# A change to a kernel

A Trainium2 kernel in Tile for eight cores. Each change is traced through the code before it is run; then its result is given, and at the end why.

## The inputs

From the reference program:

~~~python
D_MODEL = 1024
BATCH = 1
SEQ = 2048
DEPTH = 1
PLE_DIM = 256
D_MIX_SSD = D_MODEL
D_MIX_CONV = D_MODEL
D_MIX = D_MIX_SSD + D_MIX_CONV
SSD_HEAD_DIM = 64
SSD_HEADS = D_MIX_SSD // SSD_HEAD_DIM
SSD_GROUPS = 2
HEADS_PER_GROUP = SSD_HEADS // SSD_GROUPS
D_STATE = 64
SSD_CONV_W = 4
CHUNK = 128
SSD_CONV_DIM = D_MIX_SSD + 2 * SSD_GROUPS * D_STATE
SC_CONV_W = 3
IN_SPLITS = [SSD_CONV_DIM, SSD_HEADS, D_MIX_SSD, D_MIX_CONV, D_MIX_CONV, D_MIX_CONV, D_MIX_CONV]
IN_COLS = sum(IN_SPLITS)
EPS = 1e-6
kernel_name = "hybrid_ssd_shortconv_parallel_heads"
_drawn_inputs = setup_float32
def setup_float32(seed: int = 0) -> dict:
    key = jax.random.key(0)
    ks = jax.random.split(key, 16)
    f32 = jnp.float32
    x = jax.random.normal(ks[0], (BATCH, SEQ, D_MODEL), f32)
    p = jax.random.normal(ks[1], (DEPTH, BATCH, SEQ, PLE_DIM), f32)
    norm_pre = 1.0 + 0.05 * jax.random.normal(ks[2], (DEPTH, D_MODEL), f32)
    norm_post = 1.0 + 0.05 * jax.random.normal(ks[3], (DEPTH, D_MODEL), f32)
    w_in = jax.random.normal(ks[4], (DEPTH, D_MODEL, IN_COLS), f32) * D_MODEL ** -0.5
    ssd_conv_w = jax.random.normal(ks[5], (DEPTH, SSD_CONV_W, SSD_CONV_DIM), f32) * SSD_CONV_W ** -0.5
    ssd_conv_b = 0.02 * jax.random.normal(ks[6], (DEPTH, SSD_CONV_DIM), f32)
    dt0 = jnp.exp(jax.random.uniform(ks[7], (DEPTH, SSD_HEADS), f32,
                                     math.log(1e-3), math.log(1e-1)))
    dt_bias = dt0 + jnp.log(-jnp.expm1(-dt0))
    a_log = jnp.log(jax.random.uniform(ks[8], (DEPTH, SSD_HEADS), f32, 1.0, 16.0))
    d_skip = 1.0 + 0.05 * jax.random.normal(ks[9], (DEPTH, SSD_HEADS), f32)
    ssd_norm = 1.0 + 0.05 * jax.random.normal(ks[10], (DEPTH, D_MIX_SSD), f32)
    sc_conv_w = jax.random.normal(ks[11], (DEPTH, SC_CONV_W, D_MIX_CONV), f32) * SC_CONV_W ** -0.5
    w_out = jax.random.normal(ks[12], (DEPTH, D_MIX, D_MODEL), f32) * D_MIX ** -0.5
    w_ple_gate = jax.random.normal(ks[13], (DEPTH, D_MODEL, D_MODEL), f32) * D_MODEL ** -0.5
    w_ple_proj = jax.random.normal(ks[14], (DEPTH, PLE_DIM, D_MODEL), f32) * (0.5 * PLE_DIM ** -0.5)
    return {"x": x, "p": p, "norm_pre": norm_pre, "norm_post": norm_post, "w_in": w_in,
            "ssd_conv_w": ssd_conv_w, "ssd_conv_b": ssd_conv_b, "dt_bias": dt_bias,
            "a_log": a_log, "d_skip": d_skip, "ssd_norm": ssd_norm, "sc_conv_w": sc_conv_w,
            "w_out": w_out, "w_ple_gate": w_ple_gate, "w_ple_proj": w_ple_proj}
def setup_float32(seed=0):
    import zlib
    import numpy as np
    out = dict(_drawn_inputs(seed))
    spreads = {}
    factors = {'ssd_conv_b': 3.442}
    for name, (base, spread) in spreads.items():
        noise = np.random.default_rng([zlib.crc32(name.encode()), seed]).standard_normal(out[name].shape)
        drawn = base * np.exp(spread * noise) if base else spread * noise
        out[name] = __import__('jax').numpy.asarray(drawn.astype(out[name].dtype))
    for name, factor in factors.items():
        out[name] = (out[name] * factor).astype(out[name].dtype)
    return out
def setup_inputs():
    return {k: jnp.asarray(v).astype(jnp.bfloat16) for k, v in setup_float32(0).items()}
~~~

## The kernel

This version passes the check below.

~~~python
import numpy as np
import concourse.bass as bass
import concourse.tile as tile
from concourse import mybir
from concourse.libnrt import PhysicalAddress, get_fabric, logical_to_physical_core_id
_CORES = 8
BF = mybir.dt.bfloat16
F32 = mybir.dt.float32
ACTF = mybir.ActivationFunctionType
ALU = mybir.AluOpType
L = 256
HALO = 4
LX = L + HALO
D = 1024
KT = D // 128
EPS = 1e-6
C_XS, C_B, C_C, C_DT, C_Z, C_H, C_SB, C_SC, C_ZS = 0, 1024, 1152, 1280, 1296, 2320, 3344, 4368, 5392
def input_shard_spec():
    eight = ("core_a", "core_b", "hbm")
    return {"p": (None, None, eight, None)}
def kernel(tc: tile.TileContext, ins: dict, outs: list) -> None:
    nc = tc.nc
    V, A, G, PE, SP = nc.vector, nc.scalar, nc.gpsimd, nc.tensor, nc.sync
    groups = [list(range(_CORES))]
    out = outs[0]
    x_in = ins["x"][0]
    p_in = ins["p"][0, 0]
    w_in = ins["w_in"][0].rearrange("(k p) c -> p k c", p=128)
    w_out = ins["w_out"][0].rearrange("(k p) c -> p k c", p=128)
    w_gate = ins["w_ple_gate"][0].rearrange("(k p) c -> p k c", p=128)
    w_proj = ins["w_ple_proj"][0].rearrange("(k p) c -> p k c", p=128)
    sel = np.zeros((64, 16, 128), np.float32)
    sel2 = np.zeros((64, 8, 128), np.float32)
    for h in range(16):
        for base in (0, 32):
            sel[base + h, h, :] = 1.0
            sel2[base + h, h % 8, 64 * (h // 8):64 * (h // 8) + 64] = 1.0
    import ml_dtypes
    bf = ml_dtypes.bfloat16
    sel_d = nc.inline_tensor(np.concatenate([sel.reshape(64, -1), sel2.reshape(64, -1)], 1).astype(bf), name="selc")
    tri = (np.arange(128)[None, :] >= np.arange(128)[:, None]).astype(np.float32)
    cb_np = np.concatenate([tri, np.eye(128, dtype=np.float32), np.full((128, 128), 1.0 / 512, np.float32)], 1)
    cbf_d = nc.inline_tensor(cb_np.astype(bf), name="cbfc")
    pid_sp = nc.sync.partition_id()
    pid_v = nc.vector.partition_id()
    from contextlib import ExitStack
    with ExitStack() as es:
        pool = es.enter_context(tc.sbuf_pool(name="main", bufs=1))
        wpool = es.enter_context(tc.sbuf_pool(name="wst", bufs=8))
        work = es.enter_context(tc.sbuf_pool(name="work", bufs=3))
        pj = es.enter_context(tc.psum_pool(name="pj", bufs=4))
        tp = es.enter_context(tc.psum_pool(name="tp", bufs=2))
        sp = es.enter_context(tc.psum_pool(name="sp", bufs=2))
        ET = mybir.EngineType
        es.enter_context(tc.manual_schedule(engines={ET.PE, ET.Activation, ET.DVE, ET.Pool, ET.SP}))
        xt = pool.tile([128, 2, D], BF, name="xt")
        xh = pool.tile([HALO, D], BF, name="xh")
        for c in range(2):
            SP.dma_start(out=xt[:, c, :], in_=x_in[bass.ds(pid_sp * L + c * 128, 128), :])
        SP.dma_start(out=xh[:], in_=x_in[bass.ds((pid_sp * L + (2048 - HALO)) % 2048, HALO), :])
        cbf = pool.tile([128, 384], BF, name="cbf")
        A.dma_start(out=cbf[:], in_=cbf_d[:, :])
        triu, identb, ones512 = cbf[:, 0:128], cbf[:, 128:256], cbf[:, 256:384]
        rowv = lambda name: ins[name][0].rearrange("(t p) -> t p", p=128)
        kv = lambda name: ins[name][0].rearrange("k (t p) -> (k t) p", p=128)
        pn = pool.tile([8, 128], BF, name="pn")
        A.dma_start(out=pn[:], in_=rowv("norm_pre"))
        hb = pool.tile([16, 2], BF, name="hb")
        G.dma_start(out=hb[:, 0:1], in_=ins["dt_bias"][0].rearrange("(h o) -> h o", o=1))
        G.dma_start(out=hb[:, 1:2], in_=ins["a_log"][0].rearrange("(h o) -> h o", o=1))
        praw = pool.tile([50, 128], BF, name="praw")
        A.dma_start(out=praw[0:40, :], in_=kv("ssd_conv_w"))
        A.dma_start(out=praw[40:50, :], in_=rowv("ssd_conv_b"))
        selt = pool.tile([128, 24, 128], BF, name="selt")
        praw2 = pool.tile([40, 128], BF, name="praw2")
        dsk = pool.tile([40, 2], BF, name="dsk")
        G.dma_start(out=praw2[0:8, :], in_=rowv("ssd_norm"))
        G.dma_start(out=praw2[8:32, :], in_=kv("sc_conv_w"))
        G.dma_start(out=dsk[32:40, :], in_=ins["d_skip"][0].rearrange("(t q) -> t q", q=2))
        pt = pool.tile([128, 2, 256], BF, name="pt")
        npost = pool.tile([128, D], BF, name="npost")
        def wload(c0, n, name):
            t = wpool.tile([128, KT, 512], BF, name=name, tag="w")
            SP.dma_start(out=t[:, :, 0:n], in_=w_in[:, :, c0:c0 + n])
            return t
        def wload4(src, i, name):
            t = wpool.tile([128, 4, D], BF, name=name, tag="w")
            SP.dma_start(out=t[:], in_=src[:, 4 * i:4 * i + 4, :])
            return t
        wB = wload(C_B, 272, "wB")
        SP.dma_start(out=selt[0:64], in_=sel_d[:, :].rearrange("k (h m) -> k h m", m=128))
        wxs, wz = [None, None], [None, None]
        for i in range(2):
            wxs[i] = wload(C_XS + 512 * i, 512, "wxs")
            wz[i] = wload(C_Z + 512 * i, 512, "wz")
        wh, wc, wb, wzs = ([None, None] for _ in range(4))
        def sc_loads(i):
            wh[i] = wload(C_H + 512 * i, 512, "wh")
            wc[i] = wload(C_SC + 512 * i, 512, "wc")
            if i == 1:
                SP.dma_start(out=gap[:], in_=snd[0:1, 0:1])
            wb[i] = wload(C_SB + 512 * i, 512, "wb")
            wzs[i] = wload(C_ZS + 512 * i, 512, "wzs")
        sc_loads(0)
        SP.dma_start(out=pt[:], in_=p_in.rearrange("(c p) d -> p c d", p=128))
        SP.dma_start(out=npost[:], in_=ins["norm_post"][0].partition_broadcast(128))
        warm = pool.tile([128, 512], BF, name="warm", tag="xdd")
        nhalf = pool.tile([128, 1], F32, name="nhalf")
        hmask = pool.tile([128, 8], F32, name="hmask")
        onesf = pool.tile([128, 128], F32, name="onesf")
        epst = pool.tile([128, 1], F32, name="epst")
        identf = pool.tile([128, 128], F32, name="identf")
        TR = pool.tile([80, L], F32, name="TR")
        cs2 = pool.tile([128, L], BF, name="cs2")
        V.memset(warm[:], 0.0)
        G.memset(nhalf[:], -0.5)
        V.memset(hmask[:], 1.0)
        V.memset(hmask[:, 0:1], 0.0)
        V.memset(onesf[:], 1.0)
        V.memset(epst[:], EPS)
        V.memset(TR[:], 0.0)
        V.memset(cs2[:], 0.0)
        V.memset(selt[64:128], 0.0)
        wps = pj.tile([128, 512], F32, name="warm_ps", tag="pj")
        def warm_up(n, w=512):
            for i in range(n):
                PE.matmul(out=wps[:, 0:w], lhsT=warm[:, 0:128], rhs=warm[:, 0:w], start=True, stop=True)
        warm_up(7)
        par0 = pool.tile([128, 8], F32, name="par0")
        npre_b = par0[:]
        pp_ps = sp.tile([128, 8], BF, name="pp_ps", tag="sp")
        PE.transpose(out=pp_ps[:], in_=pn[:], identity=identb[0:8, 0:8])
        hbf = pool.tile([16, 4], F32, name="hbf")
        xrT = pool.tile([128, KT, LX], BF, name="xrT", tag="xn")
        xnT = pool.tile([128, KT, LX], BF, name="xnT")
        scr = pool.tile([128, 2048], F32, name="scr", tag="E")
        RB, pB, pC = (scr[:, i * LX:(i + 1) * LX] for i in range(3))
        dg = scr[:, 1024:1280].rearrange("p (c l) -> p c l", c=2)
        dth = scr[0:16, 1280:1536]
        zs = pool.tile([128, 8, L], BF, name="zs")
        st = pool.tile([128, 16], F32, name="st")
        sqj = zs[:].rearrange("p a b -> p (a b)")
        def rstd_sum(dst, s0, s1):
            V.tensor_scalar(out=dst, in0=s0, scalar1=s1, scalar2=D * EPS, op0=ALU.add, op1=ALU.add)
            G.tensor_tensor(out=dst, in0=dst, in1=nhalf[0:dst.shape[0], :], op=ALU.pow)
        V.tensor_copy(out=identf[:], in_=identb)
        V.tensor_scalar(out=par0[:], in0=pp_ps[:], scalar1=float(D) ** 0.5, scalar2=None, op0=ALU.mult)
        def squares(c):
            V.scalar_tensor_tensor(out=sqj[:, 0:512], in0=xt[:, c, 0:512], scalar=1.0, in1=xt[:, c, 0:512], op0=ALU.mult, op1=ALU.mult, accum_out=st[:, 2 * c:2 * c + 1])
            A.activation(out=sqj[:, 512:D], in_=xt[:, c, 512:D], func=ACTF.Square, accum_out=st[:, 2 * c + 1:2 * c + 2])
        def xtr(c):
            pr = []
            for h, pl in enumerate((tp, sp)):
                ps = pl.tile([128, 4, 128], BF, name="xT_ps", tag="tp" if h == 0 else "sp")
                for k in range(4 * h, 4 + 4 * h):
                    PE.transpose(out=ps[:, k - 4 * h, :], in_=xt[:, c, k * 128:(k + 1) * 128], identity=identb)
                pr.append(ps)
            return pr
        def xtr_out(c, pr):
            o = HALO + c * 128
            V.tensor_tensor(out=xrT[:, 0:4, o:o + 128], in0=pr[0][:],
                            in1=npre_b[:, 0:4].unsqueeze(2).to_broadcast([128, 4, 128]), op=ALU.mult)
            for k in range(4, KT):
                A.activation(out=xrT[:, k, o:o + 128], in_=pr[1][:, k - 4, :], func=ACTF.Copy, scale=npre_b[:, k:k + 1])
        rb = pj.tile([128, 512], F32, name="rb_ps", tag="pj")
        def diag(c):
            V.tensor_scalar(out=dg[:, c, :], in0=identf[:], scalar1=st[:, 4 + c:5 + c], scalar2=None, op0=ALU.mult)
        misc = pj.tile([128, 96], BF, name="misc_ps", tag="pj")
        pp2, psh = misc[:, 0:50], misc[:, 64:96].rearrange("p (k r) -> p k r", k=KT)
        par = pool.tile([128, 90], F32, name="par")
        cw = lambda k, t: par[:, k * 10 + t:k * 10 + t + 1]
        cbias = lambda t: par[:, 40 + t:41 + t]
        ssn = lambda t: par[:, 50 + t:51 + t]
        scw = lambda k, t: par[:, 58 + k * 8 + t:59 + k * 8 + t]
        dskp = lambda t: par[:, 82 + t:83 + t]
        sqh = pool.tile([128, KT, HALO], BF, name="sqh")
        squares(0)
        pr0 = xtr(0)
        rstd_sum(st[:, 4:5], st[:, 0:1], st[:, 1:2])
        PE.transpose(out=pp2, in_=praw[:], identity=identb[0:50, 0:50])
        warm_up(2, 256)
        squares(1)
        pr1 = xtr(1)
        rstd_sum(st[:, 5:6], st[:, 2:3], st[:, 3:4])
        V.tensor_copy(out=hbf[:, 0:2], in_=hb[:])
        xtr_out(0, pr0)
        for k in range(KT):
            PE.transpose(out=psh[:, k, :], in_=xh[:, k * 128:(k + 1) * 128], identity=identb[0:HALO, 0:HALO])
        A.activation(out=sqh[:], in_=psh, func=ACTF.Square)
        xtr_out(1, pr1)
        diag(0)
        diag(1)
        V.scalar_tensor_tensor(out=xrT[:, :, 0:HALO], in0=psh, scalar=hmask[:, bass.ds(pid_v, 1)],
                               in1=npre_b.unsqueeze(2).to_broadcast([128, KT, HALO]), op0=ALU.mult, op1=ALU.mult)
        hs_ps = tp.tile([128, HALO], F32, name="hs_ps", tag="tp")
        for k in range(KT):
            PE.matmul(out=hs_ps[:], lhsT=ones512, rhs=sqh[:, k, :], start=(k == 0), stop=(k == KT - 1))
        V.tensor_scalar(out=RB[:, 0:HALO], in0=hs_ps[:], scalar1=D * EPS / 512, scalar2=512.0, op0=ALU.add, op1=ALU.mult)
        G.tensor_tensor(out=RB[:, 0:HALO], in0=RB[:, 0:HALO], in1=nhalf[:].to_broadcast([128, HALO]), op=ALU.pow)
        V.tensor_copy(out=par[:, 0:50], in_=pp2)
        A.activation(out=hbf[:, 2:3], in_=hbf[:, 1:2], func=ACTF.Exp)
        A.preload_act_table_set("softplus")
        def proj(w, co, m, halo=True, name="pj", src=xnT):
            ps = pj.tile([128, 512], F32, name=name, tag="pj")
            n0 = 0 if halo else HALO
            for k in range(KT):
                PE.matmul(out=ps[0:m, n0:LX], lhsT=w[:, k, co:co + m], rhs=src[:, k, n0:LX], start=(k == 0), stop=(k == KT - 1))
            return ps
        dtp = proj(wB, 256, 16, halo=False, name="dt_ps", src=xrT)
        xsT = pool.tile([128, 8, L], BF, name="xsT")
        BT = pool.tile([128, L], BF, name="BT")
        CT = pool.tile([128, L], BF, name="CT")
        def conv_copy(ps, t):
            acc = work.tile([128, L], F32, name="cacc", tag="cacc", bufs=6)
            A.activation(out=acc[:], in_=ps[:, HALO:LX], func=ACTF.Copy, scale=cw(3, t))
            return acc
        def conv_taps(ps, acc, t, fill=(), e=V):
            fill = list(fill)
            for k in (2, 1, 0):
                sh = 3 - k
                if e is G:
                    tmp = scr[:, 1536:1536 + L]
                    e.tensor_scalar(out=tmp, in0=ps[:, HALO - sh:LX - sh], scalar1=cw(k, t), scalar2=None, op0=ALU.mult)
                    e.tensor_tensor(out=acc[:], in0=acc[:], in1=tmp, op=ALU.add)
                else:
                    e.scalar_tensor_tensor(out=acc[:], in0=ps[:, HALO - sh:LX - sh], scalar=cw(k, t), in1=acc[:], op0=ALU.mult, op1=ALU.add)
                if fill:
                    fill.pop(0)()
            for f in fill:
                f()
        def conv_silu(acc, t, dst):
            A.activation(out=dst, in_=acc[:], func=ACTF.Silu, bias=cbias(t))
        for c in range(2):
            PE.matmul(out=rb[:, c * 128:(c + 1) * 128], lhsT=onesf[:], rhs=dg[:, c, :], start=True, stop=True)
        A.activation(out=RB[:, HALO:LX], in_=rb[:, 0:L], func=ACTF.Copy)
        psB = proj(wB, 0, 128, src=xrT)
        V.tensor_tensor(out=dth, in0=dtp[0:16, HALO:LX], in1=RB[0:16, HALO:LX], op=ALU.mult)
        A.activation(out=TR[0:16, :], in_=dth, func=ACTF.Softplus, bias=hbf[:, 0:1])
        A.preload_act_table_set("natural_log_exp_and_others")
        for e, k0, k1, l0, l1 in ((V, 0, 5, HALO, LX), (G, 5, 8, HALO, LX), (V, 0, 8, 0, HALO)):
            e.tensor_tensor(out=xnT[:, k0:k1, l0:l1], in0=xrT[:, k0:k1, l0:l1], in1=RB[:, l0:l1].unsqueeze(1).to_broadcast([128, k1 - k0, l1 - l0]), op=ALU.mult)
        V.tensor_tensor(out=pB, in0=psB[:, 0:LX], in1=RB, op=ALU.mult)
        accB = conv_copy(pB, 8)
        psC = proj(wB, 128, 128, src=xrT)
        adt = pool.tile([16, L], F32, name="adt")
        V.tensor_scalar(out=adt[:], in0=TR[0:16, :], scalar1=hbf[:, 2:3], scalar2=-1.0, op0=ALU.mult, op1=ALU.mult)
        cs = pool.tile([16, L], F32, name="cs")
        ds = pool.tile([16, L], F32, name="ds")
        for c in range(2):
            sl = slice(c * 128, (c + 1) * 128)
            V.tensor_tensor_scan(out=cs[:, sl], data0=onesf[0:16, :], data1=adt[:, sl], initial=0.0, op0=ALU.mult, op1=ALU.add)
        V.tensor_copy(out=cs2[0:16, :], in_=cs[:])
        V.tensor_copy(out=TR[32:48, :], in_=cs[:])
        V.tensor_tensor(out=cs2[32:48, :], in0=cs[:], in1=cs2[0:16, :], op=ALU.subtract)
        V.tensor_tensor(out=pC, in0=psC[:, 0:LX], in1=RB, op=ALU.mult)
        px = [None] * 8
        acx = [None] * 8
        projx = lambda t: proj(wxs[t // 4], (t % 4) * 128, 128)
        TS = pool.tile([128, 2, 80], F32, name="TS")
        def ts_cols(w0, w1):
            tsp = tp.tile([128, 2, 80], F32, name="tsp", tag="tp")
            for c in range(2):
                PE.transpose(out=tsp[:, c, w0:w1], in_=TR[w0:w1, c * 128:(c + 1) * 128], identity=identf[w0:w1, w0:w1])
            V.tensor_copy(out=TS[:, :, w0:w1], in_=tsp[:, :, w0:w1])
        ecs = pool.tile([128, 8, L], BF, name="ecs")
        Dt = pool.tile([128, 2, 8], F32, name="Dt")
        snd = pool.tile([128, 528], BF, name="snd")
        gap = pool.tile([1, 1], BF, name="gap")
        def exps_b(jp):
            ps = sp.tile([128, 2, L], F32, name="ecs_ps", tag="sp")
            for q in range(2):
                PE.matmul(out=ps[:, q, :], lhsT=selt[:, 16 + 2 * jp + q, :], rhs=cs2[:], start=True, stop=True)
            A.activation(out=ecs[:, 2 * jp:2 * jp + 2, :], in_=ps[:], func=ACTF.Exp)
            A.activation(out=Dt[:, :, 2 * jp:2 * jp + 2], in_=ps[:].rearrange("p q (c l) -> p c q l", c=2)[:, :, :, 127], func=ACTF.Exp)
        diff = pool.tile([128, 2, 16, 128], F32, name="diff", tag="d16")
        E = pool.tile([128, 2, 16, 128], BF, name="E", tag="E")
        cbm = pool.tile([128, 2, 2, 128], BF, name="cbm")
        Bs = pool.tile([128, 2, 128], BF, name="Bs")
        dps = [None] * 8
        def dmm(hp):
            dps[hp] = sp.tile([128, 2, L], F32, name="cs_ps", tag="sp")
            for q in range(2):
                PE.matmul(out=dps[hp][:, q, :], lhsT=selt[:, 2 * hp + q, :], rhs=cs2[:], start=True, stop=True)
        def diff_v(h, c):
            V.tensor_scalar(out=diff[:, c, h, :], in0=dps[h // 2][:, h % 2, c * 128:(c + 1) * 128],
                            scalar1=TS[:, c, 32 + h:33 + h], scalar2=0.0, op0=ALU.subtract, op1=ALU.min)
        def diff_a(h, c):
            A.activation(out=diff[:, c, h, :], in_=dps[h // 2][:, h % 2, c * 128:(c + 1) * 128],
                         func=ACTF.Relu, scale=-1.0, bias=TS[:, c, 32 + h:33 + h])
        def zt_mm(t):
            return proj(wz[t // 4], (t % 4) * 128, 128, halo=False)
        def zt_act(t, ps):
            A.activation(out=zs[:, t, :], in_=ps[:, HALO:LX], func=ACTF.Silu)
        def cb_a():
            bps = tp.tile([128, 2, 128], BF, name="b_ps", tag="tp")
            for c in range(2):
                PE.transpose(out=bps[:, c, :], in_=BT[:, c * 128:(c + 1) * 128], identity=identb)
            V.tensor_copy(out=Bs[:], in_=bps[:])
        def cb_b(g):
            ps = tp.tile([128, 2, 128], F32, name="cb_ps", tag="tp")
            for c in range(2):
                sl = slice(c * 128, (c + 1) * 128)
                PE.matmul(out=ps[:, c, :], lhsT=BT[64 * g:64 * g + 64, sl], rhs=CT[64 * g:64 * g + 64, sl], start=True, stop=True)
            V.tensor_tensor(out=cbm[:, g], in0=ps[:], in1=triu.unsqueeze(1).to_broadcast([128, 2, 128]), op=ALU.mult)
        def xtile(t):
            px[t] = projx(t)
            acx[t] = conv_copy(px[t], t)
        xtile(0)
        conv_taps(px[0], acx[0], 0)
        xtile(1)
        conv_taps(px[1], acx[1], 1)
        exps_b(0)
        exps_b(1)
        accC = conv_copy(pC, 9)
        xtile(2)
        exps_b(2)
        ts_cols(0, 48)
        conv_taps(px[2], acx[2], 2)
        xtile(3)
        exps_b(3)
        for c in range(2):
            sl = slice(c * 128, (c + 1) * 128)
            A.activation(out=ds[:, sl], in_=cs[:, sl], func=ACTF.Exp, scale=-1.0, bias=cs[:, c * 128 + 127:c * 128 + 128])
        A.preload_act_table_set("silu_and_others")
        conv_taps(pB, accB, 8, e=G)
        conv_silu(acx[0], 0, xsT[:, 0, :])
        def ztile(t):
            zp = zt_mm(t)
            dmm(t)
            zt_act(t, zp)
        def diffs(hp):
            f = diff_v if hp % 2 == 0 else diff_a
            return [lambda h=h, c=c: f(h, c) for h in (2 * hp, 2 * hp + 1) for c in range(2)]
        for t in range(3, 8):
            if t > 3:
                xtile(t)
            conv_silu(acx[t - 2], t - 2, xsT[:, t - 2, :])
            ztile(t - 3)
            conv_taps(px[t], acx[t], t, diffs(t - 3))
            if t == 3:
                conv_taps(pC, accC, 9, e=G)
                G.tensor_tensor(out=TR[64:80, :], in0=ds[:], in1=TR[0:16, :], op=ALU.mult)
                G.tensor_tensor(out=snd[:, 512:528].bitcast(F32), in0=Dt[:, 0], in1=Dt[:, 1], op=ALU.mult)
                G.tensor_copy(out=praw2[32:40, :].rearrange("t (q j) -> t q j", q=2),
                              in_=dsk[32:40, :].unsqueeze(2).to_broadcast([8, 2, 64]))
            if t == 6:
                conv_silu(accB, 8, BT[:])
                conv_silu(accC, 9, CT[:])
                ts_cols(64, 80)
        xd = pool.tile([128, 2, 16, 64], BF, name="xd", tag="xd")
        xdd = pool.tile([128, 2, 16, 64], BF, name="xdd", tag="xdd")
        xps = []
        def xst(c):
            ps = tp.tile([128, 16, 64], BF, name="xs_ps", tag="tp")
            for t in range(8):
                PE.transpose(out=ps[:, 2 * t:2 * t + 2, :].rearrange("p q j -> p (q j)"), in_=xsT[:, t, c * 128:(c + 1) * 128], identity=identb)
            V.tensor_tensor(out=xdd[:, c], in0=ps[:], in1=TS[:, c, 64:80].unsqueeze(2).to_broadcast([128, 16, 64]), op=ALU.mult)
            xps.append(ps)
        for t in range(5, 8):
            if t < 7:
                conv_silu(acx[t + 1], t + 1, xsT[:, t + 1, :])
            ztile(t)
            if t == 7:
                xst(0)
                xst(1)
            for f in diffs(t):
                f()
            if t == 5:
                cb_a()
                cb_b(0)
            if t == 6:
                cb_b(1)
                pp3 = tp.tile([128, 40], BF, name="pp3", tag="tp")
                PE.transpose(out=pp3[:], in_=praw2[:], identity=identb[0:40, 0:40])
                V.tensor_copy(out=par[:, 50:90], in_=pp3[:])
        ymix = pool.tile([128, 16, L], BF, name="ymix")
        def sc_h(t):
            i, q = t // 4, t % 4
            hps = proj(wh[i], q * 128, 128)
            hs = work.tile([128, LX], BF, name="hs", tag="hs")
            A.activation(out=hs[:], in_=hps[:, 0:LX], func=ACTF.Copy)
            return hs
        def sc_c(t, hs, fill=()):
            i, q = t // 4, t % 4
            cps = proj(wc[i], q * 128, 128)
            u = work.tile([128, LX], BF, name="u", tag="u")
            V.tensor_tensor(out=u[:], in0=cps[:, 0:LX], in1=hs[:], op=ALU.mult)
            va = work.tile([128, L], F32, name="va", tag="f1")
            A.activation(out=va[:], in_=u[:, HALO:LX], func=ACTF.Copy, scale=scw(2, t))
            for f in fill:
                f()
            for k in (1, 0):
                sh = 2 - k
                V.scalar_tensor_tensor(out=va[:], in0=u[:, HALO - sh:LX - sh], scalar=scw(k, t), in1=va[:], op0=ALU.mult, op1=ALU.add)
            return va
        def sc_b(t, va):
            i, q = t // 4, t % 4
            bps_ = proj(wb[i], q * 128, 128, halo=False)
            vb = work.tile([128, L], BF, name="vb", tag="vb")
            V.tensor_tensor(out=vb[:], in0=bps_[:, HALO:LX], in1=va[:], op=ALU.mult)
            return vb
        def sc_zz(t):
            i, q = t // 4, t % 4
            zps = proj(wzs[i], q * 128, 128, halo=False)
            zz = work.tile([128, L], BF, name="zz", tag="zz")
            A.activation(out=zz[:], in_=zps[:, HALO:LX], func=ACTF.Silu)
            return zz
        def sc_z(t, vb):
            V.tensor_tensor(out=ymix[:, 8 + t, :], in0=vb[:], in1=sc_zz(t)[:], op=ALU.mult)
        def sc(t, fill=()):
            sc_z(t, sc_b(t, sc_c(t, sc_h(t), fill)))
        S = [sp.tile([128, 8, 64], F32, name="st_ps", tag="sp") for c in range(2)]
        def states(c):
            for g in range(2):
                PE.matmul(out=S[c][64 * g:64 * g + 64], lhsT=Bs[:, c, 64 * g:64 * g + 64], rhs=xdd[:, c, 8 * g:8 * g + 8, :], start=True, stop=True)
        hs0 = sc_h(0)
        states(0)
        va0 = sc_c(0, hs0)
        states(1)
        S0 = pool.tile([128, 8, 64], F32, name="S0")
        A.activation(out=S0[:], in_=S[0][:], func=ACTF.Copy)
        s1 = pool.tile([128, 8, 64], F32, name="s1")
        V.tensor_tensor(out=s1[:], in0=S0[:], in1=Dt[:, 1].unsqueeze(2).to_broadcast([128, 8, 64]), op=ALU.mult)
        V.tensor_tensor(out=snd[:, 0:512].rearrange("p (j q) -> p j q", j=8), in0=s1[:], in1=S[1][:], op=ALU.add)
        vb0 = sc_b(0, va0)
        hs1 = sc_h(1)
        R = pool.tile([128, _CORES, 528], BF, name="R")
        with tc.collective(replica_groups=groups, shared_outs=[R[:]], sems=1) as cc:
            (recv,) = cc.sems
            inc = cc.remote_dma_broadcast_einops(R[:], snd[:], remote_sem=recv, repeat="R p f -> S p R f")
            cc.wait_inc(recv, inc, acquire=[R[:]])
        sc_loads(1)
        sc_z(0, vb0)
        def xd_(c):
            V.tensor_tensor(out=xd[:, c], in0=xps[c][:], in1=TS[:, c, 0:16].unsqueeze(2).to_broadcast([128, 16, 64]), op=ALU.mult)
        dv = diff[:].rearrange("p c (h o q) l -> p c h o (q l)", o=2, q=2)
        Ev = E[:].rearrange("p c (h o q) l -> p c h o (q l)", o=2, q=2)
        A.preload_act_table_set("natural_log_exp_and_others")
        def e_exp(o, c):
            A.activation(out=Ev[:, c, :, o, :], in_=dv[:, c, :, o, :], func=ACTF.Exp, scale=1.0 - 2.0 * o)
        e_exp(0, 0)
        va1 = sc_c(1, hs1, [lambda: xd_(0)])
        e_exp(1, 0)
        vb1 = sc_b(1, va1)
        hs2 = sc_h(2)
        e_exp(0, 1)
        va2 = sc_c(2, hs2, [lambda: xd_(1)])
        e_exp(1, 1)
        sc_z(1, vb1)
        vb2 = sc_b(2, va2)
        def mm_(c, g):
            V.tensor_tensor(out=E[:, c, 8 * g:8 * g + 8, :], in0=E[:, c, 8 * g:8 * g + 8, :],
                            in1=cbm[:, g, c, :].unsqueeze(1).to_broadcast([128, 8, 128]), op=ALU.mult)
        def cs_(j0):
            V.tensor_tensor(out=ecs[:, j0:j0 + 4], in0=ecs[:, j0:j0 + 4], in1=CT[:].unsqueeze(1).to_broadcast([128, 4, L]), op=ALU.mult)
        sc_z(2, vb2)
        sc(3, [lambda: mm_(0, 0), lambda: mm_(1, 0)])
        wp = pool.tile([128, 2, D], BF, name="wp")
        SP.dma_start(out=wp[:], in_=w_proj)
        wo = [None] * 4
        for i in (2, 3, 0, 1):
            wo[i] = wload4(w_out, i, "wo")
        wg = [wload4(w_gate, i, "wg") for i in range(2)]
        Pall = diff[:].rearrange("p c h l -> p (c h l)").rearrange("p (r j q) -> p r j q", r=_CORES, j=8)
        G.memset(Pall[:, 0], 0.0)
        prev = pool.tile([128, 2, 8, 64], BF, name="prev")
        pf = pool.tile([128, 8, 64], F32, name="pf")
        def horner(e, j0, j1, rs_):
            n = j1 - j0
            for r in rs_:
                Sr = R[:, r, 0:512].rearrange("p (j q) -> p j q", j=8)[:, j0:j1]
                dst = Pall[:, r + 1, j0:j1]
                if r == 0:
                    e.tensor_copy(out=dst, in_=Sr)
                else:
                    e.tensor_tensor(out=dst, in0=Pall[:, r, j0:j1], op=ALU.mult,
                                    in1=R[:, r, 512:528].bitcast(F32)[:, j0:j1].unsqueeze(2).to_broadcast([128, n, 64]))
                    e.tensor_tensor(out=dst, in0=dst, in1=Sr, op=ALU.add)
        horner(G, 0, 8, range(7))
        sc(4, [lambda: mm_(0, 1), lambda: cs_(0)])
        sc(5, [lambda: mm_(1, 1), lambda: cs_(4)])
        yz = pool.tile([128, 8, L], BF, name="yz", tag="xdd")
        sq = pool.tile([128, 8, L], BF, name="sq", tag="xn")
        def ybank(b):
            ps = sp.tile([128, 2, L], F32, name="y_ps", tag="sp")
            for tt in range(2):
                for q in range(2):
                    h = 2 * (2 * b + tt) + q
                    for c in range(2):
                        PE.matmul(out=ps[64 * q:64 * q + 64, tt, c * 128:(c + 1) * 128], lhsT=xd[:, c, h, :], rhs=E[:, c, h, :],
                                  start=(tt == 0 and c == 0), stop=False, skip_group_check=True)
            for tt in range(2):
                for q in range(2):
                    h = 2 * (2 * b + tt) + q
                    g, j = h // 8, h % 8
                    for c in range(2):
                        PE.matmul(out=ps[64 * q:64 * q + 64, tt, c * 128:(c + 1) * 128], lhsT=prev[64 * g:64 * g + 64, c, j, :],
                                  rhs=ecs[64 * g:64 * g + 64, j, c * 128:(c + 1) * 128], start=False, stop=True, skip_group_check=True)
            for tt in range(2):
                t = 2 * b + tt
                yt = work.tile([128, L], F32, name="yt", tag="f1")
                V.scalar_tensor_tensor(out=yt[:], in0=xsT[:, t, :], scalar=dskp(t), in1=ps[:, tt, :], op0=ALU.mult, op1=ALU.add)
                V.tensor_tensor(out=yz[:, t, :], in0=yt[:], in1=zs[:, t, :], op=ALU.mult)
                A.activation(out=sq[:, t, :], in_=yz[:, t, :], func=ACTF.Square)
        pin = lambda: Pall[:, bass.ds(pid_v, 1)].rearrange("p o j q -> p (o j) q")
        def prev0():
            V.tensor_copy(out=prev[:, 0], in_=pin())
        def prev1():
            V.tensor_tensor(out=pf[:], in0=pin(), in1=Dt[:, 0].unsqueeze(2).to_broadcast([128, 8, 64]), op=ALU.mult)
        pT = pool.tile([128, 2, L], BF, name="pT")
        pps = tp.tile([128, 2, L], BF, name="pT_ps", tag="tp")
        for c in range(2):
            for k in range(2):
                PE.transpose(out=pps[:, k, c * 128:(c + 1) * 128], in_=pt[:, c, k * 128:(k + 1) * 128], identity=identb)
        prev0()
        prev1()
        V.tensor_tensor(out=prev[:, 1], in0=pf[:], in1=S0[:], op=ALU.add)
        hs6 = sc_h(6)
        A.activation(out=pT[:], in_=pps[:], func=ACTF.Copy)
        va6 = sc_c(6, hs6)
        hs7 = sc_h(7)
        vb6 = sc_b(6, va6)
        ybank(0)
        sc_z(6, vb6)
        zz7 = sc_zz(7)
        A.preload_act_table_set("natural_log_exp_and_others")
        ybank(1)
        va7 = sc_c(7, hs7)
        ybank(2)
        rs = pool.tile([128, 2, L], F32, name="rs")
        ssp = tp.tile([128, 2, L], F32, name="ss_ps", tag="tp")
        def group_norm(g):
            for i in range(4):
                PE.matmul(out=ssp[:, g, :], lhsT=ones512, rhs=sq[:, 4 * g + i, :], start=(i == 0), stop=(i == 3))
            A.activation(out=rs[:, g, :], in_=ssp[:, g, :], func=ACTF.Ln, bias=epst[:])
            A.activation(out=rs[:, g, :], in_=rs[:, g, :], func=ACTF.Exp, scale=-0.5)
        def group_out(g):
            for i in range(4):
                t = 4 * g + i
                V.scalar_tensor_tensor(out=ymix[:, t, :], in0=yz[:, t, :], scalar=ssn(t), in1=rs[:, g, :], op0=ALU.mult, op1=ALU.mult)
        vb7 = sc_b(7, va7)
        V.tensor_tensor(out=ymix[:, 15, :], in0=vb7[:], in1=zz7[:], op=ALU.mult)
        group_norm(0)
        ybank(3)
        group_out(0)
        V.tensor_scalar(out=npost[:], in0=npost[:], scalar1=float(D) ** 0.5, scalar2=None, op0=ALU.mult)
        mix = [[None, None], [None, None]]
        def mixk(c, n, ks):
            if mix[c][n] is None:
                mix[c][n] = pj.tile([128, 512], F32, name="mix_ps", tag="pj")
            for k in ks:
                PE.matmul(out=mix[c][n][:], lhsT=ymix[:, k, c * 128:(c + 1) * 128], rhs=wo[k // 4][:, k % 4, n * 512:(n + 1) * 512], start=(k == 8), stop=(k == 7))
        SCK, SSK = range(8, 16), range(0, 8)
        ple = pool.tile([128, 2, D], BF, name="ple")
        def plet_mm(c, n):
            ps = sp.tile([128, 512], F32, name="ple_ps", tag="sp")
            for k in range(2):
                PE.matmul(out=ps[:], lhsT=pT[:, k, c * 128:(c + 1) * 128], rhs=wp[:, k, n * 512:(n + 1) * 512], start=(k == 0), stop=(k == 1))
            return ps
        def plet_out(c, n, ps):
            A.activation(out=ple[:, c, n * 512:(n + 1) * 512], in_=ps[:], func=ACTF.Copy)
        def plet(c, n):
            plet_out(c, n, plet_mm(c, n))
        mixk(0, 0, SCK)
        mixk(0, 1, SCK)
        group_norm(1)
        group_out(1)
        A.preload_act_table_set("sigmoid_and_others")
        plet(0, 0)
        plet(0, 1)
        mixk(1, 0, SCK)
        x2 = pool.tile([128, 2, D], BF, name="x2", tag="xd")
        x2T = pool.tile([128, 2, KT, 128], BF, name="x2T")
        st2 = pool.tile([128, 2, 4], F32, name="st2")
        junk = pool.tile([128, D], BF, name="junk", tag="xdd")
        evt = [wpool.tile([128, _CORES - 1, 512], BF, name=f"ev{i}", tag="w") for i in range(2)]
        evq = pool.tile([128, 4, _CORES - 1, 256], BF, name="evq", tag="d16")
        every = [evt[0][:], evt[1][:]] + [evq[:, i] for i in range(4)]
        ov = out[0].rearrange("(r c p) d -> c p r d", c=2, p=128)
        def post_a(c):
            rstd_sum(st2[:, c, 3:4], st2[:, c, 0:1], st2[:, c, 1:2])
            t1 = [work.tile([128, 512], BF, name="t1", tag="t1", bufs=2) for n in range(2)]
            A.activation(out=t1[1][:], in_=mix[c][1][:], func=ACTF.Copy, scale=st2[:, c, 3:4])
            return t1
        def post_b(c, t1, between=(None, None)):
            for n in range(2):
                sl = slice(n * 512, (n + 1) * 512)
                if n == 0:
                    V.scalar_tensor_tensor(out=t1[n][:], in0=mix[c][n][:], scalar=st2[:, c, 3:4], in1=npost[:, sl], op0=ALU.mult, op1=ALU.mult)
                else:
                    V.tensor_tensor(out=t1[n][:], in0=t1[n][:], in1=npost[:, sl], op=ALU.mult)
                V.tensor_tensor(out=x2[:, c, sl], in0=t1[n][:], in1=xt[:, c, sl], op=ALU.add)
            for n in range(2):
                if between[n] is not None:
                    between[n]()
                ps = tp.tile([128, 4, 128], BF, name="x2T_ps", tag="tp")
                for k in range(4 * n, 4 * n + 4):
                    PE.transpose(out=ps[:, k - 4 * n, :], in_=x2[:, c, k * 128:(k + 1) * 128], identity=identb)
                A.activation(out=x2T[:, c, 4 * n:4 * n + 4, :], in_=ps[:], func=ACTF.Copy)
        PIECES = [(0, 0, 512), (0, 512, 512), (1, 0, 256), (1, 256, 256), (1, 512, 256), (1, 768, 256)]
        def gate_k(i, ps, ks):
            c, lo, n = PIECES[i]
            for k in ks:
                PE.matmul(out=ps[:, 0:n], lhsT=x2T[:, c, k, :], rhs=wg[k // 4][:, k % 4, lo:lo + n], start=(k == 0), stop=(k == KT - 1))
        def gate(i):
            ps = pj.tile([128, 512], F32, name="g_ps", tag="pj")
            gate_k(i, ps, range(KT))
            return ps
        def gate_th(i, ps):
            n = PIECES[i][2]
            th = work.tile([128, 512], BF, name="th", tag="th", bufs=2)
            A.activation(out=th[:, 0:n], in_=ps[:, 0:n], func=ACTF.Sigmoid)
            return th
        def emit(i, th, cc):
            c, lo, n = PIECES[i]
            sl = slice(lo, lo + n)
            o1 = work.tile([128, 512], BF, name="o1", tag="o1", bufs=2)
            V.tensor_tensor(out=o1[:, 0:n], in0=th[:, 0:n], in1=ple[:, c, sl], op=ALU.mult)
            ot = work.tile([128, 512], BF, name="ot", tag="ot", bufs=4)
            V.tensor_tensor(out=ot[:, 0:n], in0=o1[:, 0:n], in1=x2[:, c, sl], op=ALU.add)
            ev, sem = every[i], cc.sems[i]
            for arm in tc.SwitchCoreId(engines=[mybir.EngineType.Pool, mybir.EngineType.SP], n=128):
                r = arm.logical % _CORES
                at = [PhysicalAddress.from_phys(logical_to_physical_core_id(arm.logical - r + q)) for q in range(_CORES)]
                root = at[0]
                mask = lambda q: get_fabric().get_dma_mask(at[q].rid, int(at[q].se_id), root.rid, int(root.se_id))
                if r == 0:
                    G.dma_start(out=ov[c, :, 0, sl], in_=ot[:, 0:n])
                    cc.wait_entry_barrier(synchronizes=[ev])
                    cc.wait_inc(sem, sum(mask(q).bit_count() for q in range(1, _CORES)), acquire=[ev])
                    SP.dma_start(out=ov[c, :, 1:, sl], in_=ev)
                else:
                    cc.remote_dma(ev[:, r - 1, :], ot[:, 0:n], remote_sem=sem, pid=root.pnc, routing_id=root.rid, dma_engine_mask=mask(r))
        def sqsum(c, n):
            A.activation(out=junk[:, n * 512:(n + 1) * 512], in_=mix[c][n][:], func=ACTF.Square, accum_out=st2[:, c, n:n + 1])
        with tc.collective(replica_groups=groups, shared_outs=every, sems=len(PIECES)) as cc:
            for n in range(2):
                mixk(0, n, SSK)
                sqsum(0, n)
            mixk(1, 1, SCK)
            mixk(1, 0, range(0, 4))
            post_b(0, post_a(0), (None, lambda: mixk(1, 0, range(4, 6))))
            mixk(1, 0, range(6, 8))
            sqsum(1, 0)
            th0 = gate_th(0, gate(0))
            mixk(1, 1, SSK)
            emit(0, th0, cc)
            sqsum(1, 1)
            g1 = gate(1)
            t1 = post_a(1)
            th1 = gate_th(1, g1)
            plet(1, 0)
            p11 = []
            post_b(1, t1, (None, lambda: (p11.append(plet_mm(1, 1)), emit(1, th1, cc))))
            plet_out(1, 1, p11[0])
            for i in (2, 4):
                gp = [pj.tile([128, 512], F32, name="g_ps", tag="pj") for _ in range(2)]
                for ks in (range(0, 4), range(4, KT)):
                    for q in range(2):
                        gate_k(i + q, gp[q], ks)
                for q in range(2):
                    emit(i + q, gate_th(i + q, gp[q]), cc)
~~~

## The check

Each version is built for the chip and then run in the instruction-level simulator with its race detector on. The run must end, and the outputs must be finite and agree with the reference within bounds. A version can fail by a data race, a semaphore race, a deadlock, NaN or inf, wrong values, a read of memory that it has not written, or a refusal by the build. The simulator fills memory that was never written with NaN and refuses most reads of bytes that still belong to an earlier tile. Tile gives a tile its slot at its first write; tiles of one tag take their slots in the order in which the code first writes them, while other ready work may be reordered; a deadlock over slots is found when the kernel is built. The race detector takes semaphore waits and drains, with what follows from them, as order. Queue order serves between TensorE's matmuls and transposes, except in the row-tile case below; on another engine it does not order a compute instruction's write after an earlier compute instruction's read, whatever the distance. It also counts as data races, when nothing orders them, two engines on one PSUM bank and 32-partition quadrant, reads included; two matmuls from different row tiles of one tiling mode into one bank and quadrant; and two Pool instructions in which different Q7 cores both read or both write the same 16 partitions, the cores being counted from each operand's start partition. A wait on an engine's compute instruction covers its earlier compute instructions. Most reads of SBUF or PSUM bytes last written under another tensor's name are refused, padding included.

## Change 1, to the kernel above

~~~diff
--- before.py
+++ after.py
@@ -571,14 +571,19 @@
         mixk(1, 0, SCK)
         x2 = pool.tile([128, 2, D], BF, name="x2", tag="xd")
         x2T = pool.tile([128, 2, KT, 128], BF, name="x2T")
-        st2 = pool.tile([128, 2, 4], F32, name="st2")
+        st2 = pool.tile([128, 2, 8], F32, name="st2")
         junk = pool.tile([128, D], BF, name="junk", tag="xdd")
+        sq2 = pool.tile([128, D], BF, name="sq2", tag="xn")
         evt = [wpool.tile([128, _CORES - 1, 512], BF, name=f"ev{i}", tag="w") for i in range(2)]
         evq = pool.tile([128, 4, _CORES - 1, 256], BF, name="evq", tag="d16")
-        every = [evt[0][:], evt[1][:]] + [evq[:, i] for i in range(4)]
+        ev1 = evt[1][:].rearrange("p r (h d) -> p h r d", h=2)
+        every = [evt[0][:], ev1[:, 0], ev1[:, 1]] + [evq[:, i] for i in range(4)]
         ov = out[0].rearrange("(r c p) d -> c p r d", c=2, p=128)
+        def rstd_of(c, a, b):
+            G.tensor_scalar(out=st2[:, c, 3:4], in0=st2[:, c, a:a + 1], scalar1=st2[:, c, b:b + 1], scalar2=-0.5, op0=ALU.add, op1=ALU.pow)
         def post_a(c):
-            rstd_sum(st2[:, c, 3:4], st2[:, c, 0:1], st2[:, c, 1:2])
+            V.tensor_scalar(out=st2[:, c, 4:5], in0=st2[:, c, 0:1], scalar1=D * EPS, scalar2=None, op0=ALU.add)
+            rstd_of(c, 4, 1)
             t1 = [work.tile([128, 512], BF, name="t1", tag="t1", bufs=2) for n in range(2)]
             A.activation(out=t1[1][:], in_=mix[c][1][:], func=ACTF.Copy, scale=st2[:, c, 3:4])
             return t1
@@ -597,7 +602,7 @@
                 for k in range(4 * n, 4 * n + 4):
                     PE.transpose(out=ps[:, k - 4 * n, :], in_=x2[:, c, k * 128:(k + 1) * 128], identity=identb)
                 A.activation(out=x2T[:, c, 4 * n:4 * n + 4, :], in_=ps[:], func=ACTF.Copy)
-        PIECES = [(0, 0, 512), (0, 512, 512), (1, 0, 256), (1, 256, 256), (1, 512, 256), (1, 768, 256)]
+        PIECES = [(0, 0, 512), (0, 512, 256), (0, 768, 256), (1, 0, 256), (1, 256, 256), (1, 512, 256), (1, 768, 256)]
         def gate_k(i, ps, ks):
             c, lo, n = PIECES[i]
             for k in ks:
@@ -632,7 +637,10 @@
                 else:
                     cc.remote_dma(ev[:, r - 1, :], ot[:, 0:n], remote_sem=sem, pid=root.pnc, routing_id=root.rid, dma_engine_mask=mask(r))
         def sqsum(c, n):
-            A.activation(out=junk[:, n * 512:(n + 1) * 512], in_=mix[c][n][:], func=ACTF.Square, accum_out=st2[:, c, n:n + 1])
+            A.activation(out=sq2[:, n * 512:(n + 1) * 512], in_=mix[c][n][:], func=ACTF.Square, accum_out=st2[:, c, n:n + 1])
+        dgb = pool.tile([128, 128], BF, name="dgb")
+        m1 = junk
+        mt = [None, None]
         with tc.collective(replica_groups=groups, shared_outs=every, sems=len(PIECES)) as cc:
             for n in range(2):
                 mixk(0, n, SSK)
@@ -642,18 +650,38 @@
             post_b(0, post_a(0), (None, lambda: mixk(1, 0, range(4, 6))))
             mixk(1, 0, range(6, 8))
             sqsum(1, 0)
-            th0 = gate_th(0, gate(0))
-            mixk(1, 1, SSK)
-            emit(0, th0, cc)
-            sqsum(1, 1)
-            g1 = gate(1)
-            t1 = post_a(1)
-            th1 = gate_th(1, g1)
-            plet(1, 0)
-            p11 = []
-            post_b(1, t1, (None, lambda: (p11.append(plet_mm(1, 1)), emit(1, th1, cc))))
-            plet_out(1, 1, p11[0])
-            for i in (2, 4):
+            V.tensor_scalar(out=st2[:, 1, 4:5], in0=st2[:, 1, 0:1], scalar1=D * EPS, scalar2=None, op0=ALU.add)
+            V.tensor_tensor(out=m1[:, 0:512], in0=mix[1][0][:], in1=npost[:, 0:512], op=ALU.mult)
+            emit(0, gate_th(0, gate(0)), cc)
+            th1 = gate_th(1, gate(1))
+            for h in range(2):
+                hl = slice(h * 256, (h + 1) * 256)
+                for k in SSK:
+                    PE.matmul(out=mix[1][1][:, hl], lhsT=ymix[:, k, 128:256], rhs=wo[k // 4][:, k % 4, 512 + h * 256:768 + h * 256], start=False, stop=(k == 7))
+                A.activation(out=sq2[:, hl], in_=mix[1][1][:, hl], func=ACTF.Square, accum_out=st2[:, 1, 1 + h:2 + h])
+                if h == 0:
+                    emit(1, th1, cc)
+                    V.tensor_tensor(out=st2[:, 1, 5:6], in0=st2[:, 1, 4:5], in1=st2[:, 1, 1:2], op=ALU.add)
+            rstd_of(1, 5, 2)
+            V.tensor_tensor(out=m1[:, 512:D], in0=mix[1][1][:], in1=npost[:, 512:D], op=ALU.mult)
+            for n in range(2):
+                mt[n] = tp.tile([128, 4, 128], F32, name="m2T_ps", tag="tp")
+                for k in range(4 * n, 4 * n + 4):
+                    PE.matmul(out=mt[n][:, k - 4 * n, :], lhsT=xt[:, 1, k * 128:(k + 1) * 128], rhs=identb, start=(k == 4 * n), stop=False, skip_group_check=True)
+            V.tensor_scalar(out=dgb[:], in0=identb, scalar1=st2[:, 1, 3:4], scalar2=None, op0=ALU.mult)
+            th2 = gate_th(2, gate(2))
+            pl = [plet_mm(1, n) for n in range(2)]
+            plet_out(1, 0, pl[0])
+            for n in range(2):
+                for k in range(4 * n, 4 * n + 4):
+                    PE.matmul(out=mt[n][:, k - 4 * n, :], lhsT=m1[:, k * 128:(k + 1) * 128], rhs=dgb[:], start=False, stop=True, skip_group_check=True)
+                A.activation(out=x2T[:, 1, 4 * n:4 * n + 4, :], in_=mt[n][:], func=ACTF.Copy)
+            emit(2, th2, cc)
+            for n in range(2):
+                sl = slice(n * 512, (n + 1) * 512)
+                V.scalar_tensor_tensor(out=x2[:, 1, sl], in0=m1[:, sl], scalar=st2[:, 1, 3:4], in1=xt[:, 1, sl], op0=ALU.mult, op1=ALU.add)
+            plet_out(1, 1, pl[1])
+            for i in (3, 5):
                 gp = [pj.tile([128, 512], F32, name="g_ps", tag="pj") for _ in range(2)]
                 for ks in (range(0, 4), range(4, KT)):
                     for q in range(2):
~~~

### Trace

1. The diff, hunk by hunk.
- `st2` grows to `[128, 2, 8]`. `sq2` is new under tag "xn" (earlier holders `xrT`, `sq`). `evt[1]` is viewed as `ev1[:, 0]` and `ev1[:, 1]`, so `every` has seven entries. `rstd_of` on Pool replaces `rstd_sum` in `post_a`.
- `PIECES` becomes seven: piece (0,512,512) splits into two of 256.
- `sqsum` writes `sq2`. `dgb` is new, `m1 = junk` (tag "xdd"), and `mt` will use tag "tp".
- The body is rewritten: `mix[1][1]` is finished in two column halves, `x2T[:, 1]` is formed by matmuls with `dgb`, `x2[:, 1]` comes from `m1`, and the last loop runs over 3 and 5.

2. Piece bookkeeping. Indices 0 to 6 have widths 512, 256, 256, 256, 256, 256, 256. `every[0]` is `[128,7,512]`, `every[1..2]` are `[128,7,256]` with row step 512, and `every[3..6]` are `evq[:, 0..3]`, `[128,7,256]`. `sems=len(PIECES)` gives 7. Calls: emit 0, 1, 2, then 3,4 and 5,6, each once. Columns of c=0 are 0–511, 512–767, 768–1023; c=1 has four quarters. Coverage is complete.

3. Do pieces 1 and 2 collide inside `evt[1]`? Row r of piece 1 is elements 512r to 512r+255, and of piece 2 is 512r+256 to 512r+511. A remote write to `ev[:, r - 1, :]` of piece 2 may land while SP reads piece 1, but the bytes are disjoint, and each piece has its own `cc.sems[i]`. The output pieces in `ov` are interleaved by column in the same way. The `"w"` count is unchanged: four `wo`, two `wg`, two `evt`, eight slots.

4. Sums for c=0. `sqsum(0,0)` and `sqsum(0,1)` write columns 0 and 1. `post_a` writes column 4 = column 0 + D*EPS, and `rstd_of(0, 4, 1)` gives (col4 + col1)^-0.5 in column 3. That equals the old value. All operands are fp32 in SBUF; Pool already runs `tensor_scalar` with a pointer `scalar1` in `conv_taps` and `pow` in `rstd_sum`. `pow` as second op with an immediate is new in form; the Trainium skill does not say anything against it. Every operand starts at partition 0, so the Q7 cores keep to their own partitions.

5. Sums for c=1. Column 0 comes from `sqsum(1, 0)`, column 4 adds the epsilon, column 1 comes from h=0 and column 2 from h=1 via `accum_out=st2[:, 1, 1 + h:2 + h]`. Column 5 = 4 + 1 is computed after h=0, and `rstd_of(1, 5, 2)` follows h=1. Each column is written before its read, across engines that Tile synchronises.

6. `sq2` in tag "xn", one buffer. First writes run `xrT`, `sq`, `sq2`. The last readers of `sq` are the matmuls of `group_norm(1)`, placed before the collective, so the release does not depend on later work. `junk` is now first written by `V.tensor_tensor(out=m1[:, 0:512]...)`, after `group_out(1)` read `yz`. Nothing reads the old `junk` squares, so moving them loses no data.

7. Halves of `mix[1][1]`. `mixk(1, 1, SCK)` opens the bank with `start=(k == 8)` over 512 columns, setting the bits everywhere. The halves use `start=False`, columns 512+256h to 767+256h of `wo`, k=0..7; they add. No other first matmul touches that bank in between, as `gate(0)` and `gate(1)` take the slots of `mix[0][0]` and `mix[0][1]`. Values are right.

8. Could ACT's read of half 0 meet PE's write of half 1 in one bank? The PSUM rules of the Trainium skill make any two engines on one bank × quadrant a collision, different columns included. Tile serialises same-bank pairs of two engines within a tensor, so the h=1 matmuls wait for the Square. `ssp` in `group_norm` has the same form: PE half, ACT read, PE half. No cycle results: the Square needs only the h=0 matmuls.

9. Accumulation checking: these half matmuls lack `skip_group_check`, and h=0 has `stop=True` before h=1 continues. The opening matmul did cover both halves, unlike in `ybank` and `mt`, where the start covers part of the bank. How the checker treats a partial stop is not printed, so this remains a risk without a shown failure.

10. `mt`. `[128,4,128]` fp32 is 2048 bytes, one bank, two "tp" slots. The slots come from the `x2T_ps` tiles, freed by ACT copies in `post_b(0)`. For n=0: k=0 has `start=True`, clearing the bank's bits; k=1..3 find clear bits and overwrite disjoint columns. For n=1 the start is k=4. Result: `xt` chunk transposed. Later `m1` chunk as lhsT with `dgb` adds m1[tok,f]·rstd[tok], with `start=False` on set bits. By the Trainium skill's `has_written` account this is addition onto the right data; `gate(2)` and `plet_mm` write other banks. The sum is x2 transposed; a bf16 `dgb` costs about the rounding that bf16 tiles already carry.

11. `m1`: both halves read finished banks. `mix[1][0]` got k=8–15, 0–3, 4–5 and 6–7 before `sqsum(1, 0)`. One PSUM input per Vector instruction, `npost` in SBUF and scaled earlier. `x2[:, 1]` uses `m1`, column 3 and `xt`, before emits 3 to 6.

12. Slots. "pj": `gate(2)` takes a bank whose readers (gate_th 0, or `m1` and the Square of `mix[1][0]`) stand earlier; the two `gp` in each loop trip fit likewise. "sp": both `plet_mm(1, n)` are held together, two slots, freed from `plet(0, *)`. "th" has two buffers: 0, then 1, then 2 after emit 0. "ot" has four: piece 4 waits on piece 0's DMA, issued long before. Space grows by 256 bytes for `dgb` and 32 for `st2`.

13. Queue cycles. Pool meets emit 1 before `rstd_of(1, 5, 2)`. Even if the root's Pool sat on the receive wait, the peers' piece 1 needs only `th1`, `ple` and `x2[:, 0]`, none waiting on the root's rstd. `plet_out(1, 0)` and `plet_out(1, 1)` precede emits 3 to 6, and `emit(2)` reads `ple[:, 0]`.

14. Weighing: no certain fault was found. The riskiest new access is ACT's half-bank read of `mix[1][1]` beside PE's second half; it is closed by Tile's same-bank serialisation. Next are the unskipped group check on those halves and the interleaved `ev1` views. The forecast is that the version passes, with a build refusal as the chief alternative.

Verdict before the run: it passes the check (chance of passing: 78 in 100).

### Result

The version was refused by the build.

~~~text
AssertionError: tensor_scalar on nc.gpsimd: op0=add and op1=pow must each be one of bypass, add, subtract, mult, max, min, is_equal, is_gt, is_ge, is_le, is_lt, the Pool engine's TENSOR_SCALAR op set (neuron-cc: NCC_IXCG966 "Instruction engine check failed (Pool)"; a bit-vector op pair is a Vector-engine-only form there, NCC_IBIR766). not_equal and the bit-vector ops run on nc.vector.tensor_scalar; divide, pow, mod and abs_max on neither engine's tensor_scalar
~~~

## Trying a fix

The message refuses a `tensor_scalar` on the Pool engine with `op0=add` and `op1=pow`: `pow` is outside that instruction's op set, which does hold `add`. The only such line is in `rstd_of`, added by the change and called for column pairs (4, 1) and (5, 2). Step 4 let the form pass by joining two precedents: `conv_taps` runs a Pool `tensor_scalar` with `mult` only, and `rstd_sum` runs `pow` as a Pool `tensor_tensor` against `nhalf`. A repair must supply (a + b)^-0.5 in column 3 without that pairing. The message rules `pow` out of Vector's `tensor_scalar` too, so moving the line would not help. Splitting it keeps both halves on Pool and mends both calls at their one definition. No other Pool `tensor_scalar` printed uses `pow`.

~~~diff
--- before.py
+++ after.py
@@ -581,5 +581,6 @@
         ov = out[0].rearrange("(r c p) d -> c p r d", c=2, p=128)
         def rstd_of(c, a, b):
-            G.tensor_scalar(out=st2[:, c, 3:4], in0=st2[:, c, a:a + 1], scalar1=st2[:, c, b:b + 1], scalar2=-0.5, op0=ALU.add, op1=ALU.pow)
+            G.tensor_tensor(out=st2[:, c, 3:4], in0=st2[:, c, a:a + 1], in1=st2[:, c, b:b + 1], op=ALU.add)
+            G.tensor_tensor(out=st2[:, c, 3:4], in0=st2[:, c, 3:4], in1=nhalf[:], op=ALU.pow)
         def post_a(c):
             V.tensor_scalar(out=st2[:, c, 4:5], in0=st2[:, c, 0:1], scalar1=D * EPS, scalar2=None, op0=ALU.add)
~~~

Both new lines are `tensor_tensor` forms that Pool already runs, `add` in `conv_taps` and in-place `pow` in `rstd_sum`. All operands are fp32 `[128, 1]` from partition 0, so each Q7 core stays on its own partitions, and no space is added. The build stopped at the first `rstd_of`, so the later half-bank matmuls of `mix[1][1]`, the `mt` accumulation and the split `ev1` views are untested. A refusal by the group check there is the chief remaining risk. Chance of passing: 76 in 100.

The patched version stopped with an error in the simulator.

~~~text
concourse.bass_interp.WorkerFailure: Worker process crashed during simulation: 1 (exit code 1), 2 (exit code 1), 3 (exit code 1), 4 (exit code 1), 5 (exit code 1), 6 (exit code 1), 7 (exit code 1), 8 (exit code 1)
Worker 1 raised RuntimeError: I-1774: start=False matmul into mix_ps_1338 outside an open accumulation group in that PSUM bank (none started, already stopped, or the data belongs to another group): missing start=True?
(The other workers' errors are in this exception's `raised`, and on stderr.)
~~~

### A second try, on top of the first

The first fault is gone: the kernel now builds, and a second fault that the refusal hid shows. I-1774 is a `start=False` matmul into a `mix_ps` bank with no open group. `mixk(1, 1, SCK)` opens `mix[1][1]` with `k == 8`; the h=0 loop ends with `stop=(k == 7)` and closes it; the h=1 loop then continues with `start=False`, most likely I-1774. The change set this off by splitting one closing loop in two; step 9 named the risk. Leaving the group open would have ACT read half 0 inside it. The repair gives each half its own group: half 1 is opened at `k == 8` only after half 0 has stopped. That `start` clears bits, not data, so half 0 stays readable.

~~~diff
--- before.py
+++ after.py
@@ -546,9 +546,9 @@
         V.tensor_scalar(out=npost[:], in0=npost[:], scalar1=float(D) ** 0.5, scalar2=None, op0=ALU.mult)
         mix = [[None, None], [None, None]]
-        def mixk(c, n, ks):
+        def mixk(c, n, ks, lo=0, w=512):
             if mix[c][n] is None:
                 mix[c][n] = pj.tile([128, 512], F32, name="mix_ps", tag="pj")
             for k in ks:
-                PE.matmul(out=mix[c][n][:], lhsT=ymix[:, k, c * 128:(c + 1) * 128], rhs=wo[k // 4][:, k % 4, n * 512:(n + 1) * 512], start=(k == 8), stop=(k == 7))
+                PE.matmul(out=mix[c][n][:, lo:lo + w], lhsT=ymix[:, k, c * 128:(c + 1) * 128], rhs=wo[k // 4][:, k % 4, n * 512 + lo:n * 512 + lo + w], start=(k == 8), stop=(k == 7))
         SCK, SSK = range(8, 16), range(0, 8)
         ple = pool.tile([128, 2, D], BF, name="ple")
@@ -647,5 +647,5 @@
                 mixk(0, n, SSK)
                 sqsum(0, n)
-            mixk(1, 1, SCK)
+            mixk(1, 1, SCK, 0, 256)
             mixk(1, 0, range(0, 4))
             post_b(0, post_a(0), (None, lambda: mixk(1, 0, range(4, 6))))
@@ -658,6 +658,7 @@
             for h in range(2):
                 hl = slice(h * 256, (h + 1) * 256)
-                for k in SSK:
-                    PE.matmul(out=mix[1][1][:, hl], lhsT=ymix[:, k, 128:256], rhs=wo[k // 4][:, k % 4, 512 + h * 256:768 + h * 256], start=False, stop=(k == 7))
+                if h == 1:
+                    mixk(1, 1, SCK, 256, 256)
+                mixk(1, 1, SSK, h * 256, 256)
                 A.activation(out=sq2[:, hl], in_=mix[1][1][:, hl], func=ACTF.Square, accum_out=st2[:, 1, 1 + h:2 + h])
                 if h == 0:
~~~

Each 256-column half now runs k = 8 to 15 and 0 to 7 as one group, and half 1 starts after half 0 stopped, so no `start=False` matmul meets a closed group. `rb` already holds two groups side by side in one bank. Defaults leave the other `mixk` calls alone, and no slot or byte is added. What remains is later code not yet seen to run: `mt`, which follows the `ybank` idiom, and the `ev1` views. Chance of passing: 82 in 100.

The patched version passed the check.

The run confirms that both errors are gone and the outputs agree with the reference; the patched version was not run on a chip. The patch cures both faults for the check. It gives up an overlap: half 1's eight `SCK` matmuls, placed early before, now follow half 0's `Square`. No run showed which of the half matmuls I-1774 was.

## Why change 1 failed

The deciding rule comes from the build: a Pool `tensor_scalar` takes only the ops of its own set, and `pow` is not one of them. The starting kernel was protected because every `pow` stands in a `G.tensor_tensor` with `nhalf` as the exponent tensor.

The second rule comes from the simulator: a `start=False` matmul without `skip_group_check=True` needs a group still open in its bank. The matmuls of `ybank` and `mt` carry that flag, continue past a `stop=True` in their bank, and pass. In the starting kernel one `mixk(1, 1, SSK)` over all 512 columns ended the group, and `sqsum(1, 1)` read after it.

By the Trainium skill's PSUM page, the closing flag has no observable effect on hardware, and the opening matmul had set the bits of both halves. So the split sum breaks the simulator's group rule rather than the chip's addition, and the second patch mends the sum only for that rule.

On a chip. The build refuses this version, so no program exists and nothing reaches a chip.

The trace in hindsight. Step 4 went wrong. Two precedents from different instructions were merged into one, and the legality of the new form was assumed from silence. The kernel's own split was the hint: each `pow` takes the tensor `nhalf`, filled with -0.5, where an immediate would have been shorter. That pointed to the risk without stating the op set.

Step 9 saw the early `stop=True` and the missing `skip_group_check`, and left them as a risk. The first run could not show that fault, since the build stopped before it; the second run did. Step 7 holds for the `has_written` bits, but it does not answer the simulator's account of open groups. Step 14 ranked the half-bank read of `mix[1][1]` first, the group check next, and left the Pool instruction out. The patched version still reads half 0 before half 1 is written, and it passes, so step 8's argument held.

To carry over. When a change fuses two instructions into one Pool `tensor_scalar`, check each ALU op against that instruction's own op set; `pow` accepted in Pool's `tensor_tensor` does not show that `tensor_scalar` takes it. When it splits an accumulation by columns, check that no `stop=True` closes the bank's group before a later `start=False` matmul that lacks `skip_group_check=True`.
